# A change to a kernel

A Trainium2 kernel in Tile. Each change is traced through the code before it is run; then its result is given, and at the end why.

## The inputs

From the reference program:

~~~python
D_MODEL = 1024
BATCH = 1
SEQ = 512
DEPTH = 2
HEAD_DIM = 64
A_HEADS = 4
B_HEADS = 6
C_Q_HEADS = 6
C_KV_HEADS = 2
C_GROUP = C_Q_HEADS // C_KV_HEADS
A_W = A_HEADS * HEAD_DIM
B_W = B_HEADS * HEAD_DIM
C_W = C_Q_HEADS * HEAD_DIM
C_KV_W = C_KV_HEADS * HEAD_DIM
Q_BLOCK = 128
BAND_BLOCK = 128
SWA_WINDOW = 128
DILATED_PATTERNS = ((128, 1), (512, 4), (2048, 16))
ROPE_THETA = 10000.0
RMS_EPS = 1e-6
SPLIT_SIZES = (A_W, A_W, A_W, A_HEADS, A_W,
               B_W, B_W, B_W, B_W,
               C_W, C_KV_W, C_KV_W, C_W,
               D_MODEL, D_MODEL, D_MODEL)
IN_COLS = sum(SPLIT_SIZES)
kernel_name = "hybrid_fox_dilated_swa_gated_block"
_drawn_inputs = setup_inputs
def setup_inputs(seed: int = 0) -> dict:
    key = jax.random.key(seed)
    ks = jax.random.split(key, 10)
    f32 = jnp.float32
    x = jax.random.normal(ks[0], (BATCH, SEQ, D_MODEL), f32)
    norm_g = 1.0 + 0.05 * jax.random.normal(ks[1], (DEPTH, D_MODEL), f32)
    w_in = jax.random.normal(ks[2], (DEPTH, D_MODEL, IN_COLS), f32) * D_MODEL ** -0.5
    b_forget = 2.5 + 0.5 * jax.random.normal(ks[3], (DEPTH, A_HEADS), f32)
    sinks = 0.5 * jax.random.normal(ks[4], (DEPTH, C_Q_HEADS), f32)
    w_br_a = jax.random.normal(ks[5], (DEPTH, A_W, D_MODEL), f32) * A_W ** -0.5
    w_br_b = jax.random.normal(ks[6], (DEPTH, B_W, D_MODEL), f32) * B_W ** -0.5
    w_br_c = jax.random.normal(ks[7], (DEPTH, C_W, D_MODEL), f32) * C_W ** -0.5
    w_out = jax.random.normal(ks[8], (DEPTH, D_MODEL, D_MODEL), f32) * D_MODEL ** -0.5
    final_norm_g = 1.0 + 0.05 * jax.random.normal(ks[9], (D_MODEL,), f32)
    return {"x": x, "norm_g": norm_g, "w_in": w_in, "b_forget": b_forget, "sinks": sinks,
            "w_br_a": w_br_a, "w_br_b": w_br_b, "w_br_c": w_br_c, "w_out": w_out,
            "final_norm_g": final_norm_g}
def setup_inputs(seed=0):
    import zlib
    import numpy as np
    out = dict(_drawn_inputs(seed))
    spreads = {}
    factors = {'norm_g': 2.834, 'sinks': 8.0}
    for name, (base, spread) in spreads.items():
        noise = np.random.default_rng([zlib.crc32(name.encode()), seed]).standard_normal(out[name].shape)
        drawn = base * np.exp(spread * noise) if base else spread * noise
        out[name] = __import__('jax').numpy.asarray(drawn.astype(out[name].dtype))
    for name, factor in factors.items():
        out[name] = (out[name] * factor).astype(out[name].dtype)
    return out
~~~

## The kernel

This version passes the check below.

~~~python
from contextlib import ExitStack
import concourse.bass as bass
import concourse.tile as tile
from concourse import mybir
from concourse._compat import with_exitstack
F32 = mybir.dt.float32
F32R = mybir.dt.float32r
AF = mybir.ActivationFunctionType
ALU = mybir.AluOpType
P = 128
S = 512
D = 1024
L = 2
KT = 8
HD = 64
EPS = 1e-6
BIG = 1e30
COL = dict(qa=0, ka=256, va=512, fa=768, za=772, qb=1028, kb=1412, vb=1796, zb=2180,
           qc=2564, kc=2948, vc=3076, zc=3204, ga=3588, gb=4612, gc=5636)
NBR = (2, 3, 3)
CH = 520
RING = 6
def _chunks():
    out = []
    for l in range(L):
        for k in range(KT):
            out.append((("v", l, k), 512))
        for j in range(4):
            out.append((("f", l, j), 520))
        cols = []
        for n, w in (("qa", 2), ("ka", 2), ("za", 2), ("qb", 3), ("kb", 3), ("zb", 3),
                     ("qc", 3), ("kc", 1), ("zc", 3), ("ga", 8), ("gb", 8), ("gc", 8)):
            cols += [COL[n] + P * i for i in range(w)]
        for c in cols:
            for h in range(2):
                out.append((("u", l, c, h), 512))
        for br in range(3):
            for i in range(8):
                out.append((("p", l, br, i), P * NBR[br]))
        for e in range(8):
            for h in range(2):
                out.append((("o", l, e, h), 512))
    return out
def _offsets():
    off, at = {}, 0
    for key, n in _chunks():
        off[key] = (at, n)
        at += P * n
    return off, at
@with_exitstack
def tile_trunk(ctx: ExitStack, tc: tile.TileContext, xT, wpk, gT, gfT, bfg, snk,
               mask_a, mask_b, mask_c, ident_d, upper_d, cos_d, sin_d, out):
    nc = tc.nc
    off, _ = _offsets()
    sb = ctx.enter_context(tc.tile_pool(name="sb", bufs=1))
    pp = ctx.enter_context(tc.tile_pool(name="pp", bufs=1, space=bass.MemoryType.PSUM))
    ctx.enter_context(tc.manual_schedule())
    uid = [0]
    def T(shape, dt, tag, bufs=1):
        uid[0] += 1
        return sb.tile(shape, dt, tag=tag, name=f"{tag}_{uid[0]}", bufs=bufs)
    def PS(tag, bufs):
        uid[0] += 1
        return pp.tile([P, S], F32, tag=tag, name=f"{tag}_{uid[0]}", bufs=bufs)
    def mm_bank():
        return PS("mm", 3)
    def att_bank():
        return PS("att", 4)
    def pv_bank():
        return PS("pv", 1)
    def tmp():
        return T([P, S], F32, "tmp", 5)
    def rd(ap):
        return ap.bitcast(F32)
    def const(src, shape, tag):
        t = T(shape, F32, tag)
        nc.gpsimd.dma_start(t, src)
        return t
    g_sb = T([P, L, KT], F32, "g")
    nc.scalar.dma_start(g_sb, gT)
    x1d = tc.dram_tile([P, KT, S], F32, name="x1d")
    ones = T([P, 1], F32, "ones")
    nc.vector.memset(ones, 1.0)
    items = []
    deferred = []
    def add(pe, post=None, chunks=()):
        items.append((list(chunks), pe, post))
    def defer(fn):
        deferred.append(fn)
    def mm3(ps, wh, wl, xh, xl, first, last):
        nc.tensor.matmul(ps, wh, xh, start=first, stop=False)
        nc.tensor.matmul(ps, wh, xl, start=False, stop=False)
        nc.tensor.matmul(ps, wl, xh, start=False, stop=last)
    def unit(l, col):
        return [("u", l, col, h) for h in range(2)]
    def run_unit(HL, xh, xl):
        ps = mm_bank()
        for k in range(KT):
            wh, wl = HL[k // 4]
            c = (k % 4) * P
            mm3(ps, wh[:, c:c + P], wl[:, c:c + P], xh[k], xl[k], k == 0, k == KT - 1)
        return ps
    XH, XL = [None] * KT, [None] * KT
    st = {}
    def split_x(x, l, k):
        XH[k] = T([P, S], F32R, f"xh{k}")
        XL[k] = T([P, S], F32R, f"xl{k}")
        g = g_sb[:, l, k:k + 1]
        nc.scalar.activation(XH[k], x, AF.Copy, scale=g)
        nc.vector.scalar_tensor_tensor(XL[k], x, g, rd(XH[k]), op0=ALU.mult, op1=ALU.subtract)
    def square_sum(x, k):
        if k == 0:
            st["acc"] = T([P, S], F32, "acc")
            nc.scalar.activation(st["acc"], x, AF.Square)
        else:
            sq = tmp()
            nc.scalar.activation(sq, x, AF.Square)
            nc.gpsimd.tensor_tensor(st["acc"], st["acc"], sq, op=ALU.add)
    def rms_pe(_):
        ps = st["ss"] = pv_bank()
        for tb in range(4):
            nc.tensor.matmul(ps[:, tb:tb + 1], st["acc"][:, tb * P:(tb + 1) * P], ones,
                             start=True, stop=True)
    def rms_post():
        v = T([P, 4], F32, "rv")
        r0 = T([P, 4], F32, "r0")
        t = T([P, 4], F32, "rt")
        r = st["r"] = T([P, 4], F32, "r")
        nc.vector.tensor_scalar(v, st["ss"][:, 0:4], 1.0 / D, EPS, op0=ALU.mult, op1=ALU.add)
        nc.scalar.activation(t, v, AF.Ln)
        nc.scalar.activation(r0, t, AF.Exp, scale=-0.5)
        nc.vector.tensor_tensor(t, v, r0, op=ALU.mult)
        nc.vector.tensor_tensor(t, t, r0, op=ALU.mult)
        nc.vector.tensor_scalar(t, t, -0.5, 1.5, op0=ALU.mult, op1=ALU.add)
        nc.vector.tensor_tensor(r, r0, t, op=ALU.mult)
    def rbc_pe(_):
        ps = st["rb"] = pv_bank()
        for tb in range(4):
            nc.tensor.transpose(ps[:, tb * P:(tb + 1) * P],
                                st["r"][:, tb:tb + 1].to_broadcast([P, P]), st["ident"])
    def rbc_post():
        rbc = st["rbc"] = T([P, S], F32, "rbc")
        nc.scalar.copy(rbc, st["rb"])
        cosr = st["cosr"] = T([P, S], F32, "cosr")
        sinr = st["sinr"] = T([P, S], F32, "sinr")
        nc.vector.tensor_tensor(cosr, st["cos"], rbc, op=ALU.mult)
        nc.gpsimd.tensor_tensor(sinr, st["sin"], rbc, op=ALU.mult)
    def v_item(l, k):
        def pe(HL):
            if k == 0:
                st["vb"] = [att_bank() for _ in range(4)]
            wh, wl = HL[0]
            for tb in range(4):
                xh, xl = XH[k][:, tb * P:(tb + 1) * P], XL[k][:, tb * P:(tb + 1) * P]
                ps = st["vb"][tb]
                nc.tensor.matmul(ps, xh, wh[:, :S], start=k == 0, stop=False)
                nc.tensor.matmul(ps, xh, wl[:, :S], start=False, stop=False)
                nc.tensor.matmul(ps, xl, wh[:, :S], start=False, stop=k == KT - 1)
        add(pe, None, [("v", l, k)])
    def vbc_evac():
        st["VB"] = []
        for tb in range(4):
            t = T([P, 8, P], F32R, f"vb{tb}")
            ps = st["vb"][tb].rearrange("p (h d) -> p h d", h=8)
            r = st["r"][:, tb:tb + 1]
            nc.scalar.activation(t[:, :, :HD], ps, AF.Copy, scale=r)
            nc.vector.scalar_tensor_tensor(t[:, :, HD:], ps, r, rd(t[:, :, :HD]),
                                           op0=ALU.mult, op1=ALU.subtract)
            st["VB"].append(t)
    def va_item(l):
        W = 260
        def one(HL, tb, ps):
            n = 0
            for j in range(4):
                wh, wl = HL[j]
                for kk in range(2):
                    k = 2 * j + kk
                    xh, xl = XH[k][:, tb * P:(tb + 1) * P], XL[k][:, tb * P:(tb + 1) * P]
                    w = slice(kk * W, (kk + 1) * W)
                    nc.tensor.matmul(ps[:, :W], xh, wh[:, w], start=k == 0, stop=False)
                    nc.tensor.matmul(ps[:, :W], xh, wl[:, w], start=False, stop=False)
                    nc.tensor.matmul(ps[:, :W], xl, wh[:, w], start=False, stop=k == KT - 1)
        def pe(HL):
            st["va"] = []
            for tb in range(4):
                ps = att_bank() if tb == 3 else mm_bank()
                one(HL, tb, ps)
                st["va"].append(ps)
        def post():
            st["VA"] = []
            f = st["f"] = T([P, 4, 4], F32, "f")
            for tb in range(4):
                t = T([P, 4, P], F32R, f"va{tb}")
                ps = st["va"][tb]
                p3 = ps[:, :256].rearrange("p (h d) -> p h d", h=4)
                r = st["r"][:, tb:tb + 1]
                nc.vector.scalar_tensor_tensor(f[:, tb, :], ps[:, 256:260], r,
                                               st["bf"][:, 4 * l:4 * l + 4],
                                               op0=ALU.mult, op1=ALU.add)
                nc.scalar.activation(t[:, :, :HD], p3, AF.Copy, scale=r)
                nc.vector.scalar_tensor_tensor(t[:, :, HD:], p3, r, rd(t[:, :, :HD]),
                                               op0=ALU.mult, op1=ALU.subtract)
                st["VA"].append(t)
            e = T([P, 4, 4], F32, "fe")
            nc.scalar.activation(e, f, AF.Abs)
            nc.scalar.activation(e, e, AF.Exp, scale=-1.0)
            nc.scalar.activation(e, e, AF.Ln, bias=1.0)
            lf = st["lf"] = T([P, 4, 4], F32, "lf")
            nc.vector.scalar_tensor_tensor(lf, f, 0.0, e, op0=ALU.min, op1=ALU.subtract)
        return pe, post, [("f", l, j) for j in range(4)]
    def cum_pe(_):
        ps = st["cu"] = pv_bank()
        lf = st["lf"]
        o3 = ps[:, 0:16].rearrange("p (b h) -> p b h", b=4)
        nc.tensor.matmul(ps[:, 0:16], st["upper"], lf.rearrange("p b h -> p (b h)"),
                         start=True, stop=False)
        ob = ones.to_broadcast([P, P])
        for b in range(3):
            n = 3 - b
            nc.tensor.matmul(o3[:, b + 1:4, :], ob, lf[:, b:b + 1, :].to_broadcast([P, n, 4]),
                             start=False, stop=b == 2)
    def cum_post():
        c8 = T([P, 16], F32, "c8")
        ch = T([P, 16], F32R, "ch")
        cc = st["cc"] = T([P, 16, 2], F32, "cc")
        nc.vector.tensor_scalar(c8, st["cu"][:, 0:16], -8.0, None, op0=ALU.mult)
        nc.vector.tensor_copy(ch, c8)
        nc.vector.tensor_copy(cc[:, :, 0], rd(ch))
        nc.vector.tensor_tensor(cc[:, :, 1], c8, rd(ch), op=ALU.subtract)
    def crow_prep(p):
        cb = st["cb"] = T([P, 4, P], F32, "tmp", 5)
        cc = st["cc"].rearrange("p (b h) t -> p b h t", b=4)
        c4 = cb.rearrange("p b (w r) -> p b w r", w=4)
        for n, h in ((0, 2 * p + 1), (2, 2 * p)):
            nc.gpsimd.tensor_copy(c4[:, :, n:n + 2, :],
                                  cc[:, :, h, :].unsqueeze(3).to_broadcast([P, 4, 2, 32]))
    def crow_item(p):
        def pe(_):
            ps = st["cr"] = pv_bank()
            for tb in range(4):
                nc.tensor.transpose(ps[:, tb * P:(tb + 1) * P], st["cb"][:, tb, :], st["ident"])
        def post():
            ps = st["cr"]
            nc.scalar.copy(st["K2", 2 * p][HD:, :], ps[HD:, :])
            nc.scalar.copy(st["K2", 2 * p + 1][:HD, :], ps[:HD, :])
        add(pe, post)
    def qk_tile():
        return T([P, S], F32R, "qk", 12)
    def roped(ps, dst):
        t = tmp()
        nc.vector.tensor_tensor(t, ps, st["cosr"], op=ALU.mult)
        sw = tmp()
        for a, b in ((0, 32), (32, 0), (64, 96), (96, 64)):
            nc.scalar.copy(sw[a:a + 32, :], ps[b:b + 32, :])
        nc.gpsimd.tensor_tensor(sw, sw, st["sinr"], op=ALU.mult)
        nc.gpsimd.tensor_tensor(t, t, sw, op=ALU.add)
        return t
    def plain(ps):
        t = tmp()
        nc.vector.tensor_tensor(t, ps, st["rbc"], op=ALU.mult)
        return t
    def q_fill(t, h, aug):
        for o in range(2):
            a, b = slice(HD * o, HD * o + HD), slice(HD - HD * o, 2 * HD - HD * o)
            q = st["QS", h + o] = qk_tile()
            if aug:
                q2 = st["Q2", h + o] = qk_tile()
                nc.gpsimd.memset(rd(q2[b, :]), 1.0 / 32)
            nc.scalar.copy(q[a, :], t[a, :])
            nc.vector.tensor_tensor(q[b, :], t[a, :], rd(q[a, :]), op=ALU.subtract)
            if aug:
                nc.scalar.copy(q2[a, :], t[a, :])
    def k_fill(t, h, aug):
        for o in range(2):
            a, b = slice(HD * o, HD * o + HD), slice(HD - HD * o, 2 * HD - HD * o)
            kh = st["KH", h + o] = qk_tile()
            k2 = st["K2", h + o] = qk_tile()
            nc.scalar.copy(kh[a, :], t[a, :])
            nc.vector.tensor_tensor(k2[a, :], t[a, :], rd(kh[a, :]), op=ALU.subtract)
            nc.scalar.copy(kh[b, :], t[a, :])
            if not aug:
                nc.gpsimd.tensor_tensor(k2[b, :], t[a, :], rd(kh[a, :]), op=ALU.subtract)
    def qk_item(l, kind, n, h):
        rope = kind[1] != "a"
        d = {}
        def pe(HL):
            d["ps"] = run_unit(HL, XH, XL)
        def post():
            t = roped(d["ps"], None) if rope else plain(d["ps"])
            fill = q_fill if kind[0] == "q" else k_fill
            if rope:
                defer(lambda: fill(t, h, False))
            else:
                fill(t, h, True)
        add(pe, post, unit(l, COL[kind] + P * n))
    def z_item(l, kind, n, pair):
        d = {}
        def pe(HL):
            d["ps"] = run_unit(HL, XH, XL)
        def post():
            zr = tmp()
            nc.vector.scalar_tensor_tensor(zr, d["ps"], 0.25, st["rbc"], op0=ALU.mult, op1=ALU.mult)
            sz = st["sz", pair] = T([P, S], F32, "sz", 2)
            nc.scalar.activation(sz, zr, AF.Tanh, scale=2.0)
            nc.vector.scalar_tensor_tensor(sz, sz, 1.0, zr, op0=ALU.add, op1=ALU.mult)
        add(pe, post, unit(l, COL[kind] + P * n))
    NSB = (2, 2, 3, 4)
    def s_item(l, h):
        d = {}
        band = h >= 10
        def pe(_):
            q = st["QS", h]
            q2 = st["Q2", h] if h < 4 else q
            kv = h if not band else 100 + (h - 10) // 3
            kh, k2 = st["KH", kv], st["K2", kv]
            d["ps"] = []
            def blk(ps, i, a, n):
                qs = slice(i * P, (i + 1) * P)
                nc.tensor.matmul(ps, q[:, qs], kh[:, a:a + n], start=True, stop=False)
                nc.tensor.matmul(ps, q2[:, qs], k2[:, a:a + n], start=False, stop=True)
            if band:
                for b in range(2):
                    bank = att_bank()
                    for j in range(2):
                        i = 2 * b + j
                        blk(bank[:, j * 256:(j + 1) * 256], i, max(0, i - 1) * P, 256)
                    d["ps"] += [bank[:, 0:P] if b == 0 else bank[:, 0:256], bank[:, 256:512]]
            else:
                bank = att_bank()
                blk(bank[:, 0:256], 0, 0, 256)
                blk(bank[:, 256:512], 1, 0, 256)
                d["ps"] += [bank[:, 0:P], bank[:, 256:512]]
                for i, n in ((2, 384), (3, 512)):
                    bank = att_bank()
                    blk(bank[:, :n], i, 0, n)
                    d["ps"].append(bank[:, :n])
        def post():
            pt = st["P"] = T([P, 1280], F32, "P")
            ng = T([P, 4], F32, "ng", 2)
            den = T([P, 4], F32, "den", 2)
            at = 0
            blks = []
            for i in range(4):
                n = d["ps"][i].shape[-1]
                if band:
                    m = st["mc"][:, 256 - n:256]
                    init = st["nsnk"][:, l * 6 + h - 10:l * 6 + h - 9]
                else:
                    m = st["ma" if h < 4 else "mb"][:, 384 - P * i:512]
                    init = 3.0e38
                pb = pt[:, at:at + n]
                nc.vector.tensor_tensor_reduce(pb, d["ps"][i], m, -0.125, init, ALU.add, ALU.min,
                                               accum_out=ng[:, i:i + 1])
                nc.scalar.activation(pb, pb, AF.Exp, bias=ng[:, i:i + 1], scale=-1.0,
                                     accum_out=den[:, i:i + 1])
                blks.append(pb)
                at += n
            es = None
            if band:
                es = T([P, 4], F32, "es", 2)
                nc.scalar.activation(es, ng, AF.Exp, bias=st["snk"][:, l * 6 + h - 10:l * 6 + h - 9])
            def scale():
                if band:
                    nc.vector.tensor_tensor(den, den, es, op=ALU.add)
                nc.vector.reciprocal(den, den)
                for i in range(4):
                    nc.vector.tensor_scalar(blks[i], blks[i], den[:, i:i + 1], None, op0=ALU.mult)
            defer(scale)
        add(pe, post)
    def t_item(h):
        d = {}
        band = h >= 10
        def pe(_):
            pt = st["P"]
            def tr(ps, c, src):
                nc.tensor.transpose(ps[:, c * P:(c + 1) * P], pt[:, src * P:(src + 1) * P], st["ident"])
            if band:
                b0, b1 = att_bank(), att_bank()
                diag = lambda i: 0 if i == 0 else 2 * i
                prev = lambda i: 2 * i - 1
                for c, s in enumerate((diag(3), diag(1), prev(2))):
                    tr(b0, c, s)
                for c, s in enumerate((diag(2), prev(3), diag(0), prev(1))):
                    tr(b1, c, s)
                d["bk"] = [(b0, 384, 128), (b1, 512, 512)]
            else:
                at = (0, 1, 3, 6)
                b0, b1, b2 = att_bank(), att_bank(), att_bank()
                for i in range(4):
                    tr(b0, i, at[i])
                tr(b1, 0, at[3] + 3)
                for i in range(1, 4):
                    tr(b1, i, at[i] + 1)
                for i in range(2, 4):
                    tr(b2, i - 2, at[i] + 2)
                d["bk"] = [(b0, 512, 896), (b1, 512, 128), (b2, 256, 640)]
        def post():
            for bk, n, o in d["bk"]:
                hh = st["PH"][:, o:o + n]
                nc.scalar.copy(hh, bk[:, :n])
                nc.vector.tensor_tensor(st["PL"][:, o:o + n], bk[:, :n], rd(hh), op=ALU.subtract)
        add(pe, post)
    def pv_item(l, h, pair):
        d = {}
        band = h >= 10
        def pe(_):
            ps = d["ps"] = pv_bank()
            if h < 4:
                v = [st["VA"][j][:, h, :] for j in range(4)]
            else:
                n = h - 4 if not band else 6 + (h - 10) // 3
                v = [st["VB"][j][:, n, :] for j in range(4)]
            if band:
                plan = ((0, 768, 0, 256), (2, 512, 256, 256), (1, 256, 128, 256), (3, 0, 256, 256))
            else:
                plan = ((0, 896, 0, 512), (1, 256, 128, 384), (2, 640, 256, 256), (3, 0, 256, 256))
            for w, src in enumerate((st["PH"], st["PL"])):
                for m, (j, o, q, n) in enumerate(plan):
                    nc.tensor.matmul(ps[:, q:q + n], v[j], src[:, o:o + n],
                                     start=w == 0 and m == 0, stop=w == 1 and m == 3)
        def post():
            ps = d["ps"]
            o = h % 2
            if o == 0:
                st["ys"] = T([P, S], F32, "ys", 2)
            ys = st["ys"]
            yl = tmp()
            nc.scalar.copy(yl[:HD, :], ps[HD:, :])
            nc.vector.tensor_tensor(ys[HD * o:HD * o + HD, :], ps[:HD, :], yl[:HD, :], op=ALU.add)
            if o:
                nc.vector.tensor_tensor(ys, ys, st["sz", pair], op=ALU.mult)
                yh = T([P, S], F32R, "y", 10)
                yo = T([P, S], F32R, "y", 10)
                nc.scalar.copy(yh, ys)
                nc.vector.tensor_tensor(yo, ys, rd(yh), op=ALU.subtract)
                st["Y", pair] = (yh, yo)
        add(pe, post)
    def m_item(l, br, i):
        base = (0, 2, 5)[br]
        d = {}
        def pe(HL):
            d["g"] = run_unit(HL, XH, XL)
            ps = d["p"] = mm_bank()
            wh, wl = HL[2]
            n = NBR[br]
            for kk in range(n):
                yh, yo = st["Y", base + kk]
                mm3(ps, wh[:, kk * P:(kk + 1) * P], wl[:, kk * P:(kk + 1) * P], yh, yo,
                    kk == 0, kk == n - 1)
        def post():
            gr = tmp()
            nc.vector.tensor_tensor(gr, d["g"], st["rbc"], op=ALU.mult)
            nc.scalar.activation(gr, gr, AF.Tanh, scale=0.5)
            if br == 0:
                m = st["M", i] = T([P, S], F32, "mg", 8)
                nc.vector.scalar_tensor_tensor(m, gr, 1.0, d["p"], op0=ALU.add, op1=ALU.mult)
                return
            m = st["M", i]
            nc.vector.scalar_tensor_tensor(gr, gr, 1.0, d["p"], op0=ALU.add, op1=ALU.mult)
            if br == 1:
                nc.gpsimd.tensor_tensor(m, m, gr, op=ALU.add)
                return
            nc.vector.tensor_tensor(m, m, gr, op=ALU.add)
            pair = []
            for w in range(2):
                n = 2 * i + w
                pair.append(T([P, S], F32R, "qk", 12) if n < 12 else T([P, S], F32R, "y", 10))
            nc.scalar.copy(pair[0], m)
            nc.vector.tensor_tensor(pair[1], m, rd(pair[0]), op=ALU.subtract)
            st["MH", i], st["ML", i] = pair
        add(pe, post, unit(l, COL["g" + "abc"[br]] + P * i) + [("p", l, br, i)])
    def load_res(l, e):
        t = st["xr", e] = T([P, S], F32, "sz", 2)
        nc.sync.dma_start(t, xT[:, e, :] if l == 0 else x1d[:, e, :])
    def o_item(l, e):
        d = {}
        def pe(HL):
            if e == 0:
                load_res(l, 0)
                load_res(l, 1)
            d["ps"] = run_unit(HL, [st["MH", i] for i in range(8)], [st["ML", i] for i in range(8)])
        def post():
            x1 = tmp() if l == 0 else T([P, S], F32, f"xh{e}")
            nc.vector.tensor_tensor(x1, d["ps"], st["xr", e], op=ALU.add)
            if e + 2 < 8:
                load_res(l, e + 2)
            if l == 0:
                nc.sync.dma_start(x1d[:, e, :], x1)
                split_x(x1, 1, e)
            else:
                st["X2", e] = x1
            square_sum(x1, e)
        add(pe, post, [("o", l, e, h) for h in range(2)])
    xs = [T([P, S], F32, "mg", 8) for _ in range(KT)]
    def start_x(k):
        nc.scalar.dma_start(xs[k], xT[:, k, :])
    def add_list(*its):
        for f in its:
            f()
    def layer(l):
        if l == 0:
            for k in range(KT):
                v_item(0, k)
        pe, post, ch = va_item(l)
        add(lambda _: rms_pe(_), rms_post)
        def va_pe(HL):
            vbc_evac_done = []
            pe(HL)
        add(lambda _: None, vbc_evac)
        add(va_pe, post, ch)
        add(rbc_pe, rbc_post)
        qk_item(l, "qa", 0, 0)
        add(cum_pe, lambda: (cum_post(), crow_prep(0)))
        qk_item(l, "ka", 0, 0)
        crow_item(0)
        qk_item(l, "qa", 1, 2)
        def Sx(h):
            s_item(l, h)
        def Tx(h):
            t_item(h)
        def Vx(h):
            pv_item(l, h, h // 2)
        def K(kind, n, h):
            qk_item(l, kind, n, h)
        def Z(kind, n, pair):
            z_item(l, kind, n, pair)
        def M(br, i):
            m_item(l, br, i)
        fill_b = {
            0: [lambda: Z("za", 0, 0)],
            1: [lambda: (add(lambda _: None, lambda: crow_prep(1)), K("ka", 1, 2), crow_item(1))],
            2: [lambda: K("kb", 0, 4)],
            3: [lambda: K("qb", 1, 6)],
            4: [lambda: Z("zb", 0, 2)],
            5: [lambda: K("qb", 2, 8), lambda: K("kb", 2, 8)],
            6: [lambda: M(0, 1), lambda: M(0, 2)],
            7: [lambda: K("kc", 0, 100)],
            8: [lambda: K("qc", 0, 10), lambda: M(0, 4)],
            9: [lambda: K("qc", 1, 12)],
            10: [lambda: M(0, 5)],
            11: [lambda: M(0, 6), lambda: Z("zc", 0, 5)],
            12: [lambda: M(1, 0), lambda: M(1, 1)],
            13: [lambda: M(1, 2)],
            14: [lambda: M(1, 4)],
            15: [lambda: M(1, 6)],
        }
        fill_a = {
            1: [lambda: K("qb", 0, 4)],
            2: [lambda: Z("za", 1, 1)],
            3: [lambda: None],
            4: [lambda: K("kb", 1, 6)],
            5: [lambda: M(0, 0)],
            6: [lambda: None],
            7: [lambda: Z("zb", 1, 3)],
            8: [lambda: M(0, 3)],
            9: [lambda: Z("zb", 2, 4)],
            10: [lambda: K("qc", 2, 14)],
            11: [lambda: M(0, 7)],
            12: [lambda: Z("zc", 1, 6)],
            13: [lambda: Z("zc", 2, 7)],
            14: [lambda: M(1, 3)],
            15: [lambda: M(1, 5)],
        }
        for h in range(16):
            if h:
                Tx(h - 1)
                add_list(*fill_a.get(h, []))
                Vx(h - 1)
            Sx(h)
            add_list(*fill_b.get(h, []))
        Tx(15)
        M(1, 7)
        Vx(15)
        for i in range(8):
            M(2, i)
        if l == 0:
            o_item(0, 0)
            for e in range(1, 8):
                o_item(0, e)
                v_item(1, e - 1)
            v_item(1, 7)
        else:
            for e in range(8):
                o_item(l, e)
    for l in range(L):
        layer(l)
    def final_post():
        rbc_post_simple()
        for e in range(8):
            o = tmp()
            nc.vector.scalar_tensor_tensor(o, st["X2", e], st["gf"][:, e:e + 1], st["rbc"],
                                           op0=ALU.mult, op1=ALU.mult)
            nc.sync.dma_start(out[:, e, :], o)
    def rbc_post_simple():
        rbc = st["rbc"] = T([P, S], F32, "rbc")
        nc.scalar.copy(rbc, st["rb"])
    add(rms_pe, rms_post)
    add(rbc_pe, final_post)
    seq = [c for it in items for c in it[0]]
    raw, hl = {}, {}
    ptr = dict(dma=0, split=0)
    def dma_to(n):
        while ptr["dma"] < min(n, len(seq)):
            i = ptr["dma"]
            o, w = off[seq[i]]
            t = raw[i] = T([P, CH], F32, "raw", RING)
            nc.sync.dma_start(t[:, :w], bass.AP(tensor=wpk.tensor, offset=wpk.offset + o,
                                                ap=[[w, P], [1, w]]))
            ptr["dma"] += 1
    def split_to(n):
        while ptr["split"] < min(n, len(seq)):
            i = ptr["split"]
            w = off[seq[i]][1]
            h = T([P, CH], F32R, "wh", RING)
            lo = T([P, CH], F32R, "wl", RING)
            r = raw.pop(i)
            nc.scalar.copy(h[:, :w], r[:, :w])
            eng = nc.vector if i < 4 else nc.gpsimd
            eng.tensor_tensor(lo[:, :w], r[:, :w], rd(h[:, :w]), op=ALU.subtract)
            hl[i] = (h, lo)
            ptr["split"] += 1
    start_x(0)
    dma_to(2)
    start_x(1)
    for k in range(2, KT):
        start_x(k)
    dma_to(RING)
    st["ident"] = const(ident_d, [P, P], "ident")
    st["upper"] = const(upper_d, [P, P], "upper")
    st["cos"] = const(cos_d, [P, S], "cos")
    st["sin"] = const(sin_d, [P, S], "sin")
    st["bf"] = const(bass.AP(tensor=bfg.tensor, offset=bfg.offset, ap=[[0, P], [1, 4 * L]]), [P, 4 * L], "bf")
    st["snk"] = const(bass.AP(tensor=snk.tensor, offset=snk.offset, ap=[[0, P], [1, 6 * L]]), [P, 6 * L], "snk")
    st["ma"] = const(mask_a, [P, S], "ma")
    st["mb"] = const(mask_b, [P, S], "mb")
    st["mc"] = const(mask_c, [P, 256], "mc")
    st["gf"] = const(gfT, [P, KT], "gf")
    split_x(xs[0], 0, 0)
    split_to(1)
    split_x(xs[1], 0, 1)
    split_to(2)
    square_sum(xs[0], 0)
    nsnk = st["nsnk"] = T([P, 6 * L], F32, "nsnk")
    st["PH"] = T([P, 1408], F32R, "PH")
    st["PL"] = T([P, 1408], F32R, "PL")
    pos = 0
    for n, (chunks, pe, post) in enumerate(items):
        split_to(pos + len(chunks))
        dma_to(ptr["split"] + RING)
        pe([hl.pop(i) for i in range(pos, pos + len(chunks))])
        if n < KT - 1:
            if n + 2 < KT:
                split_x(xs[n + 2], 0, n + 2)
            square_sum(xs[n + 1], n + 1)
        if n == 2:
            nc.vector.tensor_scalar(nsnk, st["snk"], -1.0, None, op0=ALU.mult)
            nc.gpsimd.memset(rd(st["PH"][:, :P]), 0.0)
            nc.gpsimd.memset(rd(st["PL"][:, :P]), 0.0)
        look = pos + RING if chunks else pos + RING
        split_to(look)
        dma_to(ptr["split"] + RING)
        pos += len(chunks)
        run, deferred[:] = list(deferred), []
        for f in run:
            f()
        if post:
            post()
    for f in deferred:
        f()
def _consts():
    import numpy as np
    q = np.arange(P)[:, None]
    dist = 384 + q - np.arange(S)[None, :]
    f = np.float32
    ma = np.where(dist >= 0, 0.0, -BIG).astype(f)
    mult = (dist <= 128).astype(np.int64) + (dist % 4 == 0) + (dist % 16 == 0)
    mb = np.where((dist >= 0) & (mult > 0), 8.0 * np.log(np.maximum(mult, 1)), -BIG).astype(f)
    dc = 128 + q - np.arange(256)[None, :]
    mc = np.where((dc >= 0) & (dc <= 127), 0.0, -BIG).astype(f)
    inv = (10000.0 ** (-np.arange(0, HD, 2) / HD)).astype(f)
    ang = inv[:, None] * np.arange(S, dtype=f)[None, :]
    c, s = np.cos(ang), np.sin(ang)
    cos = np.concatenate([c, c, c, c]).astype(f)
    sin = np.concatenate([-s, s, -s, s]).astype(f)
    return dict(mask_a=ma, mask_b=mb, mask_c=mc, ident=np.eye(P, dtype=f),
                upper=np.triu(np.ones((P, P), f)), cos=cos, sin=sin)
def _pack(w_in, w_br, w_out):
    import numpy as np
    off, total = _offsets()
    flat = np.empty(total, w_in.dtype)
    def block(a):
        n, c = a.shape[0] // P, a.shape[1]
        return a.reshape(n, P, c).transpose(1, 0, 2).reshape(-1)
    for key, (o, n) in off.items():
        kind, l = key[:2]
        if kind == "v":
            r = slice(P * key[2], P * key[2] + P)
            a = np.concatenate([w_in[l, r, COL["vb"]:COL["vb"] + 384], w_in[l, r, COL["vc"]:COL["vc"] + 128]], 1)
        elif kind == "f":
            a = w_in[l, 256 * key[2]:256 * key[2] + 256, COL["va"]:COL["va"] + 260]
        elif kind == "u":
            a = w_in[l, 512 * key[3]:512 * key[3] + 512, key[2]:key[2] + P]
        elif kind == "p":
            a = w_br[key[2]][l, :, P * key[3]:P * key[3] + P]
        else:
            a = w_out[l, 512 * key[3]:512 * key[3] + 512, P * key[2]:P * key[2] + P]
        flat[o:o + P * n] = block(a)
    return flat
def kernel(x, norm_g, w_in, b_forget, sinks, w_br_a, w_br_b, w_br_c, w_out, final_norm_g):
    import numpy as _np
    import concourse.bacc as _bacc
    import concourse.tile as _tile
    from concourse.bass_utils import run_bass_kernel_spmd as _run
    x, norm_g, w_in, b_forget, sinks, w_br_a, w_br_b, w_br_c, w_out, final_norm_g = (
        _np.asarray(a) for a in (x, norm_g, w_in, b_forget, sinks, w_br_a, w_br_b, w_br_c, w_out, final_norm_g))
    arrays = dict(
        xT=x[0].T.reshape(KT, P, S).transpose(1, 0, 2),
        wpk=_pack(w_in, (w_br_a, w_br_b, w_br_c), w_out),
        gT=norm_g.reshape(L, KT, P).transpose(2, 0, 1),
        gfT=final_norm_g.reshape(KT, P).T,
        bfg=b_forget.reshape(-1),
        snk=sinks.reshape(-1),
    )
    arrays.update(_consts())
    nc = _bacc.Bacc("TRN2", target_bir_lowering=False, num_devices=1)
    feed, args = {}, []
    for name, a in arrays.items():
        a = _np.ascontiguousarray(a)
        feed[f"in_{name}_dram"] = a
        args.append(nc.dram_tensor(f"in_{name}_dram", a.shape, mybir.dt.from_np(a.dtype), kind="ExternalInput").ap())
    args.append(nc.dram_tensor("out_0_dram", (P, KT, S), F32, kind="ExternalOutput").ap())
    with _tile.TileContext(nc) as tc:
        tile_trunk(tc, *args)
    r = _run(nc, [feed], core_ids=[0])
    o = r.results[0]["out_0_dram"]
    return o.transpose(1, 0, 2).reshape(D, S).T.reshape(1, S, D)
~~~

## The check

Each version is built for the chip and then run in the instruction-level simulator with its race detector on. The run must end, and the outputs must be finite and agree with the reference within bounds. A version can fail by a data race, a semaphore race, a deadlock, NaN or inf, wrong values, a read of memory that it has not written, or a refusal by the build. The simulator fills memory that was never written with NaN and refuses most reads of bytes that still belong to an earlier tile. Tile gives a tile its slot at its first write; tiles of one tag take their slots in the order in which the code first writes them, while other ready work may be reordered; a deadlock over slots is found when the kernel is built.

## Change 1, to the kernel above

~~~diff
--- before.py
+++ after.py
@@ -110,7 +110,7 @@
         nc.vector.scalar_tensor_tensor(XL[k], x, g, rd(XH[k]), op0=ALU.mult, op1=ALU.subtract)
     def square_sum(x, k):
         if k == 0:
-            st["acc"] = T([P, S], F32, "acc")
+            st["acc"] = T([P, S], F32, "ys", 2)
             nc.scalar.activation(st["acc"], x, AF.Square)
         else:
             sq = tmp()
@@ -121,6 +121,10 @@
         for tb in range(4):
             nc.tensor.matmul(ps[:, tb:tb + 1], st["acc"][:, tb * P:(tb + 1) * P], ones,
                              start=True, stop=True)
+    def load_rope():
+        for n, src in (("cosr", cos_d), ("sinr", sin_d)):
+            st[n] = T([P, S], F32, n)
+            nc.sync.dma_start(st[n], src)
     def rms_post():
         v = T([P, 4], F32, "rv")
         r0 = T([P, 4], F32, "r0")
@@ -141,10 +145,8 @@
     def rbc_post():
         rbc = st["rbc"] = T([P, S], F32, "rbc")
         nc.scalar.copy(rbc, st["rb"])
-        cosr = st["cosr"] = T([P, S], F32, "cosr")
-        sinr = st["sinr"] = T([P, S], F32, "sinr")
-        nc.vector.tensor_tensor(cosr, st["cos"], rbc, op=ALU.mult)
-        nc.gpsimd.tensor_tensor(sinr, st["sin"], rbc, op=ALU.mult)
+        for t in (st["cosr"], st["sinr"]):
+            nc.vector.tensor_tensor(t, t, rbc, op=ALU.mult)
     def v_item(l, k):
         def pe(HL):
             if k == 0:
@@ -429,8 +431,8 @@
             nc.vector.tensor_tensor(ys[HD * o:HD * o + HD, :], ps[:HD, :], yl[:HD, :], op=ALU.add)
             if o:
                 nc.vector.tensor_tensor(ys, ys, st["sz", pair], op=ALU.mult)
-                yh = T([P, S], F32R, "y", 10)
-                yo = T([P, S], F32R, "y", 10)
+                yh = T([P, S], F32R, "y", 12)
+                yo = T([P, S], F32R, "y", 12)
                 nc.scalar.copy(yh, ys)
                 nc.vector.tensor_tensor(yo, ys, rd(yh), op=ALU.subtract)
                 st["Y", pair] = (yh, yo)
@@ -464,7 +466,7 @@
             pair = []
             for w in range(2):
                 n = 2 * i + w
-                pair.append(T([P, S], F32R, "qk", 12) if n < 12 else T([P, S], F32R, "y", 10))
+                pair.append(T([P, S], F32R, "qk", 12) if n < 12 else T([P, S], F32R, "y", 12))
             nc.scalar.copy(pair[0], m)
             nc.vector.tensor_tensor(pair[1], m, rd(pair[0]), op=ALU.subtract)
             st["MH", i], st["ML", i] = pair
@@ -507,13 +509,13 @@
             vbc_evac_done = []
             pe(HL)
         add(lambda _: None, vbc_evac)
-        add(va_pe, post, ch)
+        add(va_pe, lambda: (load_rope(), post()), ch)
         add(rbc_pe, rbc_post)
         qk_item(l, "qa", 0, 0)
         add(cum_pe, lambda: (cum_post(), crow_prep(0)))
         qk_item(l, "ka", 0, 0)
+        z_item(l, "za", 0, 0)
         crow_item(0)
-        qk_item(l, "qa", 1, 2)
         def Sx(h):
             s_item(l, h)
         def Tx(h):
@@ -526,51 +528,56 @@
             z_item(l, kind, n, pair)
         def M(br, i):
             m_item(l, br, i)
-        fill_b = {
-            0: [lambda: Z("za", 0, 0)],
-            1: [lambda: (add(lambda _: None, lambda: crow_prep(1)), K("ka", 1, 2), crow_item(1))],
-            2: [lambda: K("kb", 0, 4)],
-            3: [lambda: K("qb", 1, 6)],
-            4: [lambda: Z("zb", 0, 2)],
-            5: [lambda: K("qb", 2, 8), lambda: K("kb", 2, 8)],
-            6: [lambda: M(0, 1), lambda: M(0, 2)],
-            7: [lambda: K("kc", 0, 100)],
-            8: [lambda: K("qc", 0, 10), lambda: M(0, 4)],
-            9: [lambda: K("qc", 1, 12)],
-            10: [lambda: M(0, 5)],
-            11: [lambda: M(0, 6), lambda: Z("zc", 0, 5)],
-            12: [lambda: M(1, 0), lambda: M(1, 1)],
-            13: [lambda: M(1, 2)],
-            14: [lambda: M(1, 4)],
-            15: [lambda: M(1, 6)],
-        }
-        fill_a = {
-            1: [lambda: K("qb", 0, 4)],
-            2: [lambda: Z("za", 1, 1)],
-            3: [lambda: None],
-            4: [lambda: K("kb", 1, 6)],
-            5: [lambda: M(0, 0)],
-            6: [lambda: None],
-            7: [lambda: Z("zb", 1, 3)],
-            8: [lambda: M(0, 3)],
-            9: [lambda: Z("zb", 2, 4)],
-            10: [lambda: K("qc", 2, 14)],
-            11: [lambda: M(0, 7)],
-            12: [lambda: Z("zc", 1, 6)],
-            13: [lambda: Z("zc", 2, 7)],
-            14: [lambda: M(1, 3)],
-            15: [lambda: M(1, 5)],
+        def A1k():
+            add(lambda _: None, lambda: crow_prep(1))
+            K("ka", 1, 2)
+            crow_item(1)
+        plan = {
+            "b0": [lambda: K("qa", 1, 2)],
+            "a1": [lambda: Z("za", 1, 1)],
+            "b1": [A1k],
+            "a2": [lambda: K("qb", 0, 4)],
+            "b2": [lambda: K("kb", 0, 4)],
+            "a3": [lambda: Z("zb", 0, 2)],
+            "b3": [lambda: K("qb", 1, 6)],
+            "a4": [lambda: K("kb", 1, 6)],
+            "b4": [lambda: Z("zb", 1, 3)],
+            "a5": [lambda: M(0, 0)],
+            "b5": [lambda: K("qb", 2, 8)],
+            "a6": [lambda: K("kb", 2, 8)],
+            "b6": [lambda: M(0, 1)],
+            "a7": [lambda: M(0, 2)],
+            "b7": [lambda: K("kc", 0, 100)],
+            "a8": [lambda: M(0, 3)],
+            "b8": [lambda: K("qc", 0, 10)],
+            "a9": [lambda: Z("zb", 2, 4)],
+            "b9": [lambda: K("qc", 1, 12), lambda: Z("zc", 0, 5)],
+            "a10": [lambda: M(0, 4)],
+            "b10": [lambda: K("qc", 2, 14)],
+            "a11": [lambda: M(0, 5)],
+            "b11": [lambda: M(0, 6)],
+            "a12": [lambda: M(0, 7)],
+            "b12": [lambda: M(1, 0)],
+            "a13": [lambda: Z("zc", 1, 6)],
+            "b13": [lambda: M(1, 1)],
+            "a14": [lambda: M(1, 2)],
+            "b14": [lambda: Z("zc", 2, 7)],
+            "a15": [lambda: M(1, 3)],
+            "b15": [lambda: M(1, 4)],
+            "a16": [lambda: M(1, 5)],
+            "b16": [lambda: M(1, 6), lambda: M(1, 7)],
         }
         for h in range(16):
             if h:
                 Tx(h - 1)
-                add_list(*fill_a.get(h, []))
+                add_list(*plan[f"a{h}"])
                 Vx(h - 1)
             Sx(h)
-            add_list(*fill_b.get(h, []))
+            add_list(*plan[f"b{h}"])
         Tx(15)
-        M(1, 7)
+        add_list(*plan["a16"])
         Vx(15)
+        add_list(*plan["b16"])
         for i in range(8):
             M(2, i)
         if l == 0:
@@ -627,8 +634,6 @@
     dma_to(RING)
     st["ident"] = const(ident_d, [P, P], "ident")
     st["upper"] = const(upper_d, [P, P], "upper")
-    st["cos"] = const(cos_d, [P, S], "cos")
-    st["sin"] = const(sin_d, [P, S], "sin")
     st["bf"] = const(bass.AP(tensor=bfg.tensor, offset=bfg.offset, ap=[[0, P], [1, 4 * L]]), [P, 4 * L], "bf")
     st["snk"] = const(bass.AP(tensor=snk.tensor, offset=snk.offset, ap=[[0, P], [1, 6 * L]]), [P, 6 * L], "snk")
     st["ma"] = const(mask_a, [P, S], "ma")
~~~

### Trace

**Step 1. The hunks in order.**
- `square_sum`: `acc` moves from its own tag to tag `ys`, 2 slots.
- `load_rope` is new: tiles `cosr` and `sinr` are filled by sync DMA from `cos_d` and `sin_d`.
- `rbc_post`: both are multiplied in place by `rbc` on Vector.
- `pv_item` and `m_item`: tag `y` grows from 10 to 12 slots.
- `layer`: the va post becomes `load_rope(), post()`; `za` 0 moves ahead of `crow_item(0)`; `qa` 1 leaves the preamble.
- `fill_a`/`fill_b` become `plan`, with keys a1..a16 and b0..b16. Tags `qk`, `sz`, `y`, `mg`, `tmp` and the deferred list are touched.
- The constants `cos` and `sin` are removed.

**Step 2. Space and names.** A [P, S] fp32 tile takes 2 KiB per partition. Removed: `acc`, `cos`, `sin` = 6 KiB. Added: two `y` slots = 4 KiB. The total shrinks. `st["cos"]` and `st["sin"]` were read only in the old `rbc_post`, which is rewritten, so no dangling name remains. The dict `plan` in `layer` and the tuple `plan` inside `pv_item` live in different scopes.

**Step 3. `acc` in `ys`.** Could it block or be overwritten? In layer 0 it is written before item 0 and last read in `rms_pe`. The first `ys` is written in V0, much later. For layer 1 it is allocated in the post of `o_item(0,0)`, after pair 7's `ys` had its last reader `yo` in V15. The final `acc` follows the same path. At most two tiles of the tag are live. Closed by `rms_pe` preceding every `Vx`.

**Step 4. `cosr`/`sinr`.** Is the data in place before the multiply? `load_rope` runs in the va item's post, and the `rbc_pe` item comes next with `tensor_tensor(t, t, rbc)`. It names the same tile the DMA wrote, so Tile inserts the wait. In layer 1, `T(...)` with one slot makes a new tile. Its DMA waits for layer 0's readers, the last being the rope of `qc` 2 at b10, long emitted. The table is loaded afresh, so layer 0's `rbc` is not multiplied in twice. The multiply has SBUF operands, all starting at partition 0. For their slots, earlier raw weight DMAs on the sync queue wait only on splits already emitted, since `dma_to(ptr["split"] + RING)` reaches back to raw tiles already split. The closure `post` is not rebound in `layer`.

**Step 5. Deferred `scale`.** The list runs after the next item's `pe`. If T(h) directly followed S(h), it would transpose unscaled P. The loop places `plan[f"b{h}"]` between them. b0..b15 each hold at least one item (b0 `qa` 1, b4 `zb` 1, b14 `zc` 2, b15 M(1,4)). T(h) therefore always sees scaled P.

**Step 6. Deferred rope fills.** A roped K item must have another item before the S that uses it. An a-slot is followed by V, each of b0..b15 by T. `qb` 0 at a2 fills in V1; `kb` 0 at b2 fills in T2; both are needed at S4. `qb` 1 at b3 and `kb` 1 at a4 are needed at S6. `qb` 2 at b5 and `kb` 2 at a6 are needed at S8. `kc` at b7 and `qc` 0 at b8 are needed at S10, `qc` 1 at b9 at S12, `qc` 2 at b10 at S14. Unroped: `qa` 1 at b0 and `ka` 1 with `crow_item(1)` at b1, before S2. All are in time.

**Step 7. `qk`, 12 slots, numbered, taking the strict case that tile n needs tile n−12 released.**
- 0-3 `qa` 0, 4-7 `ka` 0, 8-11 `qa` 1 at b0: exactly 12.
- 12-15 `ka` 1 at b1 need 0-3: released by S1, emitted before.
- 16-17 `qb` 0 need 4-5: released by S0. 18-21 `kb` 0, filled in T2, need 6-9; 8-9 are head 2's, released by S2.
- 22-23 `qb` 1, filled in T3, need 10-11 (head 3): S3 done.
- 24-27 `kb` 1 at a4 need 12-15: S3 done. Twelve are then live.
- 28-29 `qb` 2 after S5 need 16-17; 30-33 need 18-21: released.
- 34-37 `kc` after S7 need 22-25: heads 6 and 7 done.
- 38-39 need 26-27; 40-41 need 28-29, released by S8 and S9; 42-43 need 30-31.
- The merged tiles for i<6 take twelve after S15, when every head has finished.

No tile waits for a later-emitted reader.

**Step 8. `sz`, 2 slots.** Pair 0 is in the preamble, pair 1 at a1. Pair 2 at a3 needs pair 0, released in V1. Pair 3 at b4 needs pair 1, released in V3 just before. Pair 4 at a9 needs pair 2 (V5). Pair 5 at b9 needs pair 3 (V7). Pair 6 at a13 needs pair 4 (V9). Pair 7 at b14 needs pair 5 (V11). Each comes before its own use: V7 after b4, V9 after a9, V15 after b14. The two `xr` tiles come after V15.

**Step 9. `y`, 12 slots.** Pairs 0-5 fill twelve at V11. Pair 6 at V13 needs pair 0, whose last reader is M(0,7) at a12: earlier. Pair 7 at V15 needs pair 1: same reader. Four merged tiles at M(2,6) and M(2,7) need pairs 2 and 3, last read by M(1,7) in b16, before the M(2) loop.

**Step 10. Coverage of M.** Branch 0: a5, b6, a7, a8, a10, a11, b11, a12 give i=0..7 in order. Branch 1: b12, b13, a14, a15, b15, a16, b16 twice give 0..7. M(0,0) at a5 follows V3, which makes pair 1. M(1,0) at b12 follows V9, which makes pair 4. Each `st["M", i]` exists before it is added to.

**Step 11. `tmp`, 5 slots, and `crow`.** Does the moved `za` 0 starve a slot while `cb` lives? Between `crow_prep(0)` and the transpose, only `ka`'s `t` and `zr` are taken: three live. In A1k it is `cb` and `t`. `crow_item(0)`'s post writes K2 before S0's `pe` is emitted. A roped `t` held across one `pe` adds at most one.

**Step 12. PSUM.** The tags still sum to 3+4+1 = 8 banks. Every bank's evacuation is the post of its own item, except `vb`, evacuated before `va_pe` takes an `att` bank. The `pv` chain cum, crow, V0 stays in order.

**Step 13. Weights.** `seq` is built from the items and offsets are looked up by key, so the new order needs no repacking. The first eight items remain `v_item`, keeping the `n < KT - 1` and `n == 2` actions valid.

**Step 14. Weighing.** No fault was found. The riskiest new access is the in-place multiply on the reloaded `cosr`, closed by `st[n] = T(...)` plus its DMA in each layer. The tightest slot case is `kb` 1, which brings `qk` to 12 live, closed by S3 coming before a4. The forecast is a pass.

Verdict before the run: it passes the check (chance of passing: 91 in 100).

### Result

The version passed the check.

## Why change 1 passed

A near version deadlocked:

~~~text
DeadlockException: Deadlock detected!
Tile y_750_3397 (needed by I-3399, InstTensorCopy from kernel.py::434) is waiting for a slot of tag 'y' of pool 'sb' (bufs=10); all of that tag's slots are held by y_386_1696, y_387_1697, y_463_2041, y_464_2042, y_541_2406, y_542_2407, y_614_2737, y_615_2738, y_682_3067, y_683_3068.
Tile raw_763_3488 (needed by I-3489, InstDMACopy from kernel.py::612) is waiting for a slot of tag 'raw' of pool 'sb' (bufs=6); all of that tag's slots are held by raw_733_3316, raw_734_3318, raw_735_3320, raw_746_3387, raw_747_3389, raw_748_3391.
[cut]
~~~

From that version to this one (the hunks that bear on the fault; 5 others are left out):

~~~diff
--- before.py
+++ after.py
@@ -430,6 +432,6 @@
             if o:
                 nc.vector.tensor_tensor(ys, ys, st["sz", pair], op=ALU.mult)
-                yh = T([P, S], F32R, "y", 10)
-                yo = T([P, S], F32R, "y", 10)
+                yh = T([P, S], F32R, "y", 12)
+                yo = T([P, S], F32R, "y", 12)
                 nc.scalar.copy(yh, ys)
                 nc.vector.tensor_tensor(yo, ys, rd(yh), op=ALU.subtract)
@@ -465,5 +467,5 @@
             for w in range(2):
                 n = 2 * i + w
-                pair.append(T([P, S], F32R, "qk", 12) if n < 12 else T([P, S], F32R, "y", 10))
+                pair.append(T([P, S], F32R, "qk", 12) if n < 12 else T([P, S], F32R, "y", 12))
             nc.scalar.copy(pair[0], m)
             nc.vector.tensor_tensor(pair[1], m, rd(pair[0]), op=ALU.subtract)
~~~

The rule is in the stated slot behaviour: tiles of one tag take slots in first-write order, and a slot is freed only after its holder's last reader. The tight place is V15, which writes pair 7's `yh`. The new plan puts `M(1, 6), M(1, 7)` in "b16", after `Vx(15)`, and M(1,7) is the last reader of pair 2.

With 12 slots, pair 7 reuses pair 1, whose last reader is M(0,7) at "a12", already emitted. The lines that hold this are `yh = T([P, S], F32R, "y", 12)` and its match for `yo`.

The near version had 10. Recounting tile numbers from the code makes y_386/387 pair 2, y_682/683 pair 6 and y_750 pair 7. The message therefore shows pair 7 waiting for a slot while pairs 2 to 6 hold all ten. Pair 2 waits for M(1,7). The second bank of M(1,7) likely needs M(1,6)'s gate bank, read by Vector behind the `yo` subtract, which needs the blocked `yh`. The six raw tiles likely wait for Scalar splits queued behind that same copy; the cut message does not print this cycle.

The earlier passing kernel also had 10 slots, protected by `M(1, 7)` standing before `Vx(15)`.

On a chip. No chip run of this version is shown, and a pass in the simulator leaves that open.

The trace in hindsight. The forecast was right. Step 9 decided it: pair 6 takes pair 0's slots and pair 7 pair 1's, both last read by M(0,7) at a12, and the merged tiles need pairs 2 and 3 after M(1,7). Recounted, it holds. Step 14 ranked the in-place multiply and `qk` highest and did not name V15, where pairs 2 to 7 fill all twelve `y` slots while M(1,6) and M(1,7) are still to come. The pass settles, for the build and simulator, the slot doubts over `qk`, `sz`, `tmp` and `ys` and the rope reload.

To carry over. When a reordering moves the last reader of a pooled tile past a later tile's first write in the same tag, recount the tag's slots: where `manual_schedule` fixes the engines' order, take the strict case that tile n needs the last reader of tile n minus bufs to be emitted already.
